# A change to a kernel

A Trainium2 kernel in raw Bass. Each change is traced through the code before it is run; then its result is given, and at the end why.

## The inputs

From the reference program:

~~~python
D_MODEL = 2048
BATCH = 1
SEQ = 256
DEPTH = 1
MEM_LEN = 256
EPS = 1e-6
POOL_WINDOWS = (2, 4, 8, 16)
POOL_GROUP_DIM = D_MODEL // 8
POOL_DIM = POOL_GROUP_DIM * len(POOL_WINDOWS)
HGRN_DK = 128
HGRN_DV = 128
HGRN_HEADS = D_MODEL // 256
HGRN_DIM = HGRN_HEADS * HGRN_DK
MIX_DIM = POOL_DIM + HGRN_DIM
IN_DIM = POOL_DIM + 4 * HGRN_DIM
CHUNK = 64
XATTN_HEADS = 4
XATTN_HEAD_DIM = D_MODEL // XATTN_HEADS
N_GROUPS = 4
EXPERTS_PER_GROUP = 4
N_EXPERTS = N_GROUPS * EXPERTS_PER_GROUP
TOP_K_INNER = 2
D_EXPERT = D_MODEL // 4
DEPTH_2 = 2
MIX_A = D_MODEL
MIX_B = D_MODEL
MIX = MIX_A + MIX_B
H_A = 8
DV_A = MIX_A // H_A
DK_A = DV_A // 2
QK_A = H_A * DK_A
H_B = 8
DB = MIX_B // H_B
CONV_W = 4
LRU_C = 8.0
SEG_SIZES = [2 * QK_A, MIX_A, MIX_A, MIX_A, H_A, H_A, MIX_B, MIX_B]
SPLIT_AT = [int(s) for s in np.cumsum(SEG_SIZES)[:-1]]
N_IN = int(sum(SEG_SIZES))
_drawn_inputs = setup_inputs
def setup_inputs(seed=0):
    out = dict(first_inputs(seed))
    for name, value in second_inputs(seed + 1).items():
        if name != "x":
            out[name + "_2"] = value
    return out
def setup_inputs(seed=0):
    import zlib
    import numpy as np
    out = dict(_drawn_inputs(seed))
    spreads = {}
    factors = {'norm_xattn': 3.342,
     'norm_mem': 5.196,
     'norm_ffn': 2.679,
     'i_bias_2': 49.152,
     'head_norm_g_2': 4.895,
     'b_a_2': 64.0,
     'b_x_2': 38.924,
     'final_g_2': 8.478}
    for name, (base, spread) in spreads.items():
        noise = np.random.default_rng([zlib.crc32(name.encode()), seed]).standard_normal(out[name].shape)
        drawn = base * np.exp(spread * noise) if base else spread * noise
        out[name] = __import__('jax').numpy.asarray(drawn.astype(out[name].dtype))
    for name, factor in factors.items():
        out[name] = (out[name] * factor).astype(out[name].dtype)
    return out
~~~

## The kernel

This version passes the check below. Parts that the changes do not touch are left out, as marked.

~~~python
from contextlib import ExitStack
import concourse.bass as bass
from concourse import mybir
ALU = mybir.AluOpType
ACT = mybir.ActivationFunctionType
AX = mybir.AxisListType
F32 = mybir.dt.float32
F32R = mybir.dt.float32r
I32 = mybir.dt.int32
U8 = mybir.dt.uint8
P = 128
S = 256
TT = S // P
D = 2048
KT = D // P
# ... lines 16 to 39 left out
        self.eng, self.sem, self.n = eng, sem, 0
# ... lines 41 to 46 left out
def vec_table():
# ... lines 48 to 55 left out
    tiles.append(at)
    at = 0
    for l in range(LAYERS):
        put(f"qk_conv{l}", 64)
        put(f"lru_conv{l}", 64)
        tiles.append(at)
# ... lines 62 to 64 left out
        tiles.append(at)
        at = 0
    return rows, tiles
def program(nc, t, out):
    with ExitStack() as ctx:
        def sb(name, shape, dt=F32):
            return ctx.enter_context(nc.sbuf_tensor(name, shape, dt))
        def sem(name):
            return ctx.enter_context(nc.semaphore(name))
        raw = sb("raw", [P, CHUNKS, 4, COLS])
        w_hi = sb("w_hi", [P, HSLOTS, 2, COLS], F32R)
        w_lo = sb("w_lo", [P, HSLOTS, 2, COLS], F32R)
        x = sb("x", [P, TT, D])
        a_hi = sb("a_hi", [P, KT, S], F32R)
        a_lo = sb("a_lo", [P, KT, S], F32R)
# ... lines 80 to 94 stand in the diff
        v_dram = nc.dram_tensor("mem_values", (XHEADS, P, TT * XD), F32).ap()
        pooled_dram = nc.dram_tensor("pooled_spill", (P, 8 * S), F32).ap()
        small_at = [0]
# ... lines 98 to 104 stand in the diff
        rstd = tiny(4).rearrange("p (e t) -> p e t", t=TT)
        neg_half = tiny(1)
        lb = tiny(8)
        omlb = tiny(8)
        lam_c = tiny(2 * 16).rearrange("p (l c) -> p l c", l=LAYERS)
        lam_p = tiny(2 * 16).rearrange("p (l c) -> p l c", l=LAYERS)
        lam_t = [tiny(2 * 16).rearrange("p (l c) -> p l c", l=LAYERS) for _ in range(6)]
        ss16 = tiny(16)
        rs16 = tiny(16)
        mx = tiny(2)
        nmx = tiny(2)
# ... lines 116 to 122 stand in the diff
        rden4 = tiny(4).rearrange("p (t h) -> p t h", t=TT)
        bn = tiny(4 * 6).rearrange("p (a b) -> p a b", a=4)
        mv4 = tiny(4 * 2).rearrange("p (a b) -> p a b", a=4)
        ve4 = tiny(4)
        rs4 = tiny(4)
        gate_bias = tiny(4)
        rt_l = tiny(40).rearrange("p (t c) -> p t c", t=TT)
        rt_rank = tiny(4)
        rt_m, rt_m2, rt_m3, rt_dm, rt_w, rt_w1, rt_w2, rt_pg = (tiny(2) for _ in range(8))
        rt_gd, rt_ge, rt_og, rt_sel, rt_t, rt_o1, rt_o2 = (
            tiny(8).rearrange("p (t c) -> p t c", t=TT) for _ in range(7))
        def sc(at, *shape):
            n = 1
            for s in shape:
                n *= s
            ap = SC[:, at:at + n]
            if len(shape) == 2:
                return ap.rearrange("p (a b) -> p a b", a=shape[0])
            if len(shape) == 3:
                return ap.rearrange("p (a b c) -> p a b c", a=shape[0], b=shape[1])
            return ap
        xf = x[:].rearrange("p t d -> p (t d)")
        row_stage = sc(0, 5, P)
        iota_s = SC[:, 640:768].bitcast(I32)
        iota_t = SC[:, 768:896].bitcast(I32)
# ... lines 148 to 153 stand in the diff
        vb = sc(6144, TT, 1024)
        scb = sc(8192, 3, HEADS, P)
# ... lines 156 to 173 left out
        probT = sc(8704, TT, S)
        gs = sc(2048, 4 * S)
# ... lines 176 to 182 stand in the diff
        xt_hi, xt_lo = ([tile[:, 4 + 4 * c:8 + 4 * c, :].rearrange("p k t -> p (k t)")
                         .rearrange("p (t c) -> p t c", t=TT) for c in range(SPLIT)]
# ... lines 185 to 202 left out
        w_if = sc(13328, KT, 16)
        vx = sc(4096, TT, 2, S + 1)
        so = sc(5136, TT, COLS)
        sz = sc(6160, TT, COLS)
# ... lines 207 to 213 stand in the diff
        gain_e = sc(2048, D)
        Dm = sc(12560, 2, 384)
# ... lines 216 to 276 left out
        rt_in = sem("rt_in")
# ... lines 278 to 296 left out
        hid_lo = sem("hid_lo")
        gain_in = sem("gain_in")
# ... lines 299 to 304 stand in the diff
        gates_ok = sem("gates_ok")
        xi_ok = sem("xi_ok")
# ... lines 307 to 313 left out
        y_ok = sem("y_ok")
        lru_hi = sem("lru_hi")
# ... lines 316 to 323 stand in the diff
        col_ok = sem("col_ok")
        bc_mm = sem("bc_mm")
# ... lines 326 to 340 left out
        xor_ok = sem("xor_ok")
# ... lines 342 to 390 left out
        MOE_READS = U["moe"] // 2 + PAIR_FREE
# ... lines 392 to 406 left out
        def _(sp):
# ... lines 408 to 449 left out
            sp.dma_start(w_rt[:, :, 0:4], rowview(t["router_group"][0])).then_inc(rt_in, 16)
            sp.dma_start(w_rt[:, :, 4:20], rowview(t["router_expert"][0])).then_inc(rt_in, 16)
# ... lines 452 to 470 left out
            for l in range(LAYERS):
                if l:
                    sp.wait_ge(mh_lo, 4 * l)
                sp.dma_start(w_if, w_in2[l][:, :, IG2:IG2 + 16]).then_inc(wif_in, 16)
# ... lines 475 to 506 left out
        def _(pe):
            nc.tensor.sem_inc(used, HALF_FREE)
            def mm_tokens(r, hi, lo, k, s, q, last, tiles=TT):
                for T in range(tiles):
                    o = pairs[:, r, T, :]
                    tok = slice(T * P, (T + 1) * P)
# ... lines 513 to 516 left out
            def mm_features(r, hi, lo, k, s, q, last):
                for f in range(4):
# ... lines 519 to 522 left out
                    nc.tensor.matmul(o, w_hi[:, s, q, fs], lo[:, k, :], start=False, stop=False,
                                     skip_group_check=True)
                    m = nc.tensor.matmul(o, w_lo[:, s, q, fs], hi[:, k, :], start=False, stop=last,
                                         skip_group_check=True)
# ... lines 527 to 584 left out
            unit(pair_count(U["u"]), H["u"], 0, mm_features, a_hi, a_lo, need=need,
                 hooks={i: (lambda c=i - 4: turn(1, c, xs_first)) for i in range(4, 8)})
# ... lines 587 to 589 left out
            def level(l):
# ... lines 591 to 598 left out
                for h in range(HEADS):
# ... lines 600 to 603 left out
                    for T in range(TT):
                        tok = slice(T * P, (T + 1) * P)
# ... lines 606 to 609 left out
            for j, name in enumerate(("i", "g")):
                for r in range(2):
                    l = 4 * j + 2 * r
                    hooks = {1: (lambda l=l: level(l)), 5: (lambda l=l + 1: level(l))}
                    if l == 0:
                        hooks[0] = lambda: level(-1)
                    unit(pair_count(U[name] + r), H[name] + r * HALVES, r, mm_tokens, a_hi, a_lo,
                         hooks=hooks)
# ... lines 618 to 650 left out
            unit(pair_count(U["mk"] + 1), H["mk"] + HALVES, 1, mm_features, b_hi, b_lo,
                 hooks={7: heads_turn})
            unit(pair_count(U["mk"] + 2), H["mk"] + 2 * HALVES, 0, mm_features, b_hi, b_lo,
                 hooks={7: pool_mix})
# ... lines 655 to 671 left out
            def turn_probs(j):
                pe.wait_ge(att_p, j + 1)
                for M in range(TT):
                    for T in range(TT):
                        m = nc.tensor.transpose(misc[:, 1, M * S + T * P:M * S + (T + 1) * P],
                                                prob[:, T, M * P:(M + 1) * P], ident[:])
# ... lines 678 to 688 left out
            for j in range(XHEADS):
                hooks = {}
                if j:
                    hooks = {3: (lambda j=j - 1: scores(j)), 5: (lambda j=j - 1: turn_probs(j)),
                             7: (lambda j=j - 1: attend(j))}
                unit(pair_count(U["wq"] + j), H["wq"] + j * HALVES, j % 2, mm_features, a_hi, a_lo,
                     need=ready(2) if j == 0 else {}, hooks=hooks)
            last = XHEADS - 1
            unit(pair_count(U["wo"]), H["wo"], 0, mm_tokens, b_hi, b_lo,
                 need={0: (att_lo, last), 6: (att_lo, XHEADS)},
                 hooks={1: lambda: scores(last), 3: lambda: turn_probs(last), 5: lambda: attend(last)})
            for r in range(1, 4):
                unit(pair_count(U["wo"] + r), H["wo"] + r * HALVES, r % 2, mm_tokens, b_hi, b_lo)
# ... lines 702 to 717 stand in the diff
                one = ones[:, 0:P]
                nc.tensor.matmul(misc[:, 1, 0:16], upto, chosen[:, 0, :], start=True, stop=True)
# ... lines 720 to 725 left out
            def experts(tiles):
                def mm_slots(r, hi, lo, k, s, q, last):
                    return mm_tokens(r, hi, lo, k, s, q, last, tiles=tiles)
                def gather(e, c):
                    if c == 0:
                        pe.wait_ge(pick_ok, e + 1)
                    for k in range(4):
                        for T in range(TT):
                            o = misc[:, 2 * (c % 2) + k // 2, (k % 2) * S:(k % 2) * S + tiles * P]
                            fs = slice(k * P, (k + 1) * P)
                            first, last = T == 0, T == TT - 1
                            if c < SPLIT:
                                to = pick_r[:, T, 0:tiles * P]
                                nc.tensor.matmul(o, xt_hi[c][:, T, fs], to, start=first, stop=False)
                                m = nc.tensor.matmul(o, xt_lo[c][:, T, fs], to, start=False, stop=last)
                            else:
                                m = nc.tensor.matmul(o, xs_all[:, c, T, fs], pick[:, T, 0:tiles * P],
# ... lines 743 to 780 left out
                unit(pc(U["moe0"]), H["moe0"], 0, mm_slots, a_hi, a_lo, need=filled(0),
                     hooks={6: first_turn})
                unit(pc(U["moe0"] + 1), H["moe0"] + HALVES, 1, mm_slots, a_hi, a_lo,
                     hooks=gather_hooks(1))
                with pe.Fori(0, EXPERTS - 1) as e:
# ... lines 786 to 788 left out
                    unit(e * 5 + MOE_READS, e * 24 + H["moe"], 0, mm_slots, a_hi, a_lo,
                         need=filled(e + 1),
                         hooks={4: lambda: scatter(e, e + MOE_READS), 7: next_turn})
# ... lines 792 to 819 left out
            def lru_gates(l, j, a):
# ... lines 821 to 825 left out
                for m_ in range(2):
                    for f in range(2):
                        for k in range(2):
                            m = nc.tensor.matmul(misc[:, 2 * m_ + a, f * S:(f + 1) * S],
                                                 w_ax[:, m_, 2 * a + k, f * P:(f + 1) * P],
                                                 xc[:, 2 * a + k, :], start=k == 0, stop=k == 1)
# ... lines 832 to 855 stand in the diff
                for g, r in enumerate((R_U, R_E)):
                    for T in range(TT):
                        m = nc.tensor.transpose(misc[:, 2, g * 16 + T * 8:g * 16 + T * 8 + 8],
                                                rowv[:, r, T * P:(T + 1) * P], ident[0:8, 0:8])
                m.then_inc(col_t, 1)
            def decay(l, j):
# ... lines 862 to 867 left out
                for a in range(2):
                    h = 2 * j + a
                    nc.tensor.matmul(misc[:, 0, a * S:(a + 1) * S], sel[:, h, :], rowv[:, R_M, :],
# ... lines 871 to 893 left out
            def turn_heads(l, j):
# ... lines 895 to 898 left out
                for k in range(4):
                    for T in range(TT):
                        m = nc.tensor.transpose(
                            misc[:, k // 2, (k % 2) * S + T * P:(k % 2) * S + (T + 1) * P],
                            hh[:, T, k * P:(k + 1) * P], ident[:])
                m.then_inc(hz_t, 1)
            for l in range(LAYERS):
                for c in range(4):
                    turn(4 + l, c, xs_late)
                for n in range(8):
                    hooks = {}
                    if n >= 2 and n % 2 == 0:
                        j = n // 2 - 1
                        hooks = {0: (lambda j=j: lru_gates(l, j, 0)), 2: (lambda j=j: lru_gates(l, j, 1))}
                    unit(pc(U[f"lru{l}"] + n), H[f"lru{l}"] + n * HALVES, n % 2, mm_features, a_hi,
                         a_lo, need=ready(4 + l) if n == 0 else {}, hooks=hooks)
                for n in range(4):
                    hooks = {}
                    if n == 0:
                        hooks = {0: lambda: lru_gates(l, 3, 0), 2: lambda: lru_gates(l, 3, 1)}
# ... lines 919 to 926 stand in the diff
                    for r in range(3):
                        n = 3 * j + r
                        hooks = {}
                        if r == 0:
                            hooks = {0: lambda: decay(l, j)}
                            if j:
                                hooks[5] = lambda: turn_heads(l, j - 1)
                        if r == 2:
                            hooks = {0: lambda: numerators(l, j)}
                        unit(pc(U[f"voz{l}"] + n), H[f"voz{l}"] + n * HALVES, n % 2, mm_tokens, a_hi,
                             a_lo, hooks=hooks)
                for n in range(4):
                    unit(pc(U[f"wa{l}"] + n), H[f"wa{l}"] + n * HALVES, n % 2, mm_tokens, b_hi, b_lo,
                         need={0: (mh_lo, 4 * l + 3), 6: (mh_lo, 4 * l + 4)} if n == 0 else {},
                         hooks={5: lambda: turn_heads(l, 3)} if n == 0 else {})
        @block.gpsimd
        def _(pool):
            step = Steps(pool, pool_s)
            g = nc.gpsimd
            step(g.memset(ident[:], 0.0))
            step.wait()
            g.affine_select(out=ident[:], in_=ident[:], compare_op=ALU.not_equal, fill=1.0, base=0,
                            pattern=[[-1, P]], channel_multiplier=1).then_inc(consts, 1)
            step(g.memset(causal[:], 0.0))
# ... lines 951 to 963 stand in the diff
                g.tensor_tensor(rstd[:, event % 2, :], var, neg_half.to_broadcast([P, TT]),
# ... lines 965 to 967 left out
            for j in range(2):
                copied(pool, U["u"] + j)
                for gg in range(2):
# ... lines 971 to 973 left out
                    while s < wdw:
                        g.tensor_copy(dst[:, :, 0:s], src[:, :, 0:s])
                        step(g.tensor_tensor(dst[:, :, s:S], src[:, :, s:S], src[:, :, 0:S - s],
                                             ALU.add))
# ... lines 978 to 984 left out
                    step(g.tensor_tensor(uu, dst, uu, ALU.subtract))
# ... lines 986 to 989 left out
            for l in range(LEVELS):
# ... lines 991 to 999 left out
                g.tensor_tensor(Xv[:, :, 0, :], av[:, :, 0, B - 1:B].to_broadcast([P, n, B]),
                                av[:, :, 0, :], ALU.subtract).then_inc(sub_p, 1)
# ... lines 1002 to 1008 left out
            g.iota(slot_i, pattern=[[1, S]], base=1, channel_multiplier=0).then_inc(slots_in, 1)
# ... lines 1010 to 1038 left out
        def _(act):
# ... lines 1040 to 1055 left out
            def half(count, load, i):
# ... lines 1057 to 1059 left out
                a.activation(w_hi[:, i % HSLOTS], raw[:, i // 2, 2 * (i % 2):2 * (i % 2) + 2, :],
                             ACT.Copy).then_inc(hi_done, 1)
# ... lines 1062 to 1173 left out
            a.activation(a_hi[:, 8:16, :], misc[:].rearrange("p b (f t) -> p (b f) t", f=2),
                         ACT.Identity, scale=col("hgrn_norm")).then_inc(m_hi, 1)
# ... lines 1176 to 1197 left out
            def q_copy(j):
                u = U["wq"] + j
                done("wq", j)
                read(a.activation(qh[:, j % 2].rearrange("p (f t) -> p f t", f=4), bank4(u),
                                  ACT.Copy), u)
# ... lines 1203 to 1209 left out
            def probs_back(j):
                act.wait_ge(att_t, j + 1)
                a.activation(probT, misc[:, 1].rearrange("p (m t) -> p m t", m=TT), ACT.Copy)\
                 .then_inc(att_pt, 1)
            def attended_hi(j):
                act.wait_ge(att_o, j + 1)
                a.activation(b_hi[:, 4 * j:4 * j + 4, :],
                             misc[:, 2:4].rearrange("p b (f t) -> p (b f) t", f=2), ACT.Copy)\
# ... lines 1218 to 1225 left out
            attended_hi(2)
            run(2); q_copy(3); run(1); soft_exp(3); run(2); probs_back(3); run(2); attended_hi(3)
# ... lines 1228 to 1233 stand in the diff
                split_hi(3, c, a_hi, "norm_ffn")
            for c in range(SPLIT):
                act.wait_ge(xs_ok, 13 + c)
                a.activation(xt_hi[c], xs_all[:, c], ACT.Copy).then_inc(xt_h, 1)
# ... lines 1238 to 1240 left out
            def hidden_hi(e):
                act.wait_ge(hid_mm, e + 1)
                a.activation(b_hi[:, 0:4, :].rearrange("p k t -> p (k t)"),
                             misc[:, 0:2].rearrange("p b c -> p (b c)"), ACT.Copy).then_inc(hid_hi, 1)
            def gathered_hi(e, c):
                act.wait_ge(picked, e * 4 + (c + 1))
                for k in range(4):
                    m = a.activation(a_hi[:, 4 * c + k, :],
                                     misc[:, 2 * (c % 2) + k // 2, (k % 2) * S:(k % 2 + 1) * S],
                                     ACT.Identity, scale=col("norm_ffn", 4 * c + k))
                m.then_inc(pick_hi, 1)
            def place_copy(e):
                act.wait_ge(place_mm, e + 1)
                a.activation(place.rearrange("p s t -> p (s t)"), misc[:, 2, :], ACT.Copy)\
# ... lines 1255 to 1299 left out
            def lru_unit(l, m_):
                todo = {i: [] for i in range(9)}
# ... lines 1302 to 1340 left out
                def y_hi(j):
                    act.wait_ge(y_ok, 4 * l + j + 1)
                    a.activation(b_hi[:, 4 * j:4 * j + 4, :], Zb, ACT.Copy).then_inc(lru_hi, 1)
# ... lines 1344 to 1348 left out
                if m_ <= 7 and m_ % 2 == 1:
                    todo[3].append(lambda: pad_copy(m_ // 2))
                if 9 <= m_ <= 12:
                    todo[3].append(lambda: pad_copy(4 + m_ - 9))
                if 2 <= m_ <= 8 and m_ % 2 == 0:
                    j = m_ // 2 - 1
                    todo[3].append(lambda: z_silu(j))
                    todo[4].append(lambda: sigmoids(j))
                    todo[6].append(lambda: exps(j))
                if 3 <= m_ <= 9 and m_ % 2 == 1:
                    j = (m_ - 3) // 2
                    todo[2].append(lambda: root(j))
                    todo[7].append(lambda: y_hi(j))
                if 10 <= m_ <= 13:
                    todo[1].append(lambda: qk_silu(m_ - 10))
                return todo
            def work(todo):
                for i in range(9):
                    for f in todo.get(i, []):
                        f()
                    if i < 8:
                        run(1)
            for l in range(LAYERS):
# ... lines 1372 to 1382 stand in the diff
                    step.wait()
                    step(a.activation(rowv[:, R_A, :], rowv[:, R_A, :], ACT.Exp, scale=-1.0))
# ... lines 1385 to 1390 stand in the diff
                def weights(j):
                    act.wait_ge(dm_ok, 4 * l + j + 1)
# ... lines 1393 to 1398 left out
                def v_copy(j):
# ... lines 1400 to 1402 left out
                    for T in range(TT):
                        m = a.activation(vx[:, T, :, 0:S],
                                         pairs[:, u % 2, T, :].rearrange("p (h v) -> p h v", h=2),
                                         ACT.Copy)
# ... lines 1407 to 1419 left out
                def head_hi(j):
                    act.wait_ge(hz_t, 4 * l + j + 1)
                    for k in range(4):
                        m = a.activation(b_hi[:, 4 * j + k, :],
                                         misc[:, k // 2, (k % 2) * S:(k % 2 + 1) * S],
                                         ACT.Identity, scale=col(f"head_norm{l}", 4 * j + k))
# ... lines 1426 to 1431 stand in the diff
                        todo[4].append(rows_2)
                    work(todo)
                for j in range(4):
                    todo = {4: [lambda: weights(j)]}
                    if j:
                        todo[3] = [lambda: z_copy(j - 1)]
                        todo[7] = [lambda: head_hi(j - 1)]
                    work(todo)
# ... lines 1440 to 1447 left out
        def _(dve):
# ... lines 1449 to 1455 left out
            def half(count, i):
                dve.wait_ge(hi_done, count)
                v.tensor_tensor(w_lo[:, i % HSLOTS], raw[:, i // 2, 2 * (i % 2):2 * (i % 2) + 2, :],
                                w_hi[:, i % HSLOTS].bitcast(F32), ALU.subtract).then_inc(lo_done, 1)
# ... lines 1460 to 1463 left out
            def split_lo(N, c, dst_hi, dst_lo, gain):
                n = 4 * N + c
                dve.wait_ge(n_hi, n + 1)
                for k in range(4):
                    m = v.scalar_tensor_tensor(
                        dst_lo[:, 4 * c + k, :], misc[:, 2 * (n % 2) + k // 2, (k % 2) * S:(k % 2 + 1) * S],
                        col(gain, 4 * c + k), dst_hi[:, 4 * c + k, :].bitcast(F32), ALU.mult, ALU.subtract)
                m.then_inc(n_lo, 1)
            def variance(event):
                dve.wait_ge(squares, event + 1)
                step(v.tensor_reduce(var, sq_part, AX.X, ALU.add))
                step.wait()
                v.tensor_scalar(var, var, 1.0 / D, EPS, ALU.mult, ALU.add).then_inc(var_ok, 1)
# ... lines 1477 to 1486 left out
                m.then_inc(xs_ok, 1)
# ... lines 1488 to 1494 stand in the diff
            step.wait()
            v.reciprocal(inv, inv).then_inc(inv_ok, 1)
# ... lines 1497 to 1503 stand in the diff
            m.then_inc(vecs_ok, 1)
# ... lines 1505 to 1507 left out
            v.tensor_tensor(lam_t[5][:, 0, 0:8], cols("lb0", 8), cols("lb1", 8), ALU.subtract)\
# ... lines 1509 to 1513 left out
            for c in range(2):
                split_lo(0, c, a_hi, a_lo, "norm_mix")
                scale_slice(0, 0, c + 2, x, xs_first)
            dve.wait_ge(lam_a, 1)
            v.tensor_scalar(lam_t[2], lam_t[1], 1.0, None, ALU.add).then_inc(lam_d, 1)
            for c in range(2, 4):
                split_lo(0, c, a_hi, a_lo, "norm_mix")
# ... lines 1521 to 1533 left out
            step(v.tensor_scalar(y_, y_, -1.0, None, ALU.add)); step.wait()
            dve.wait_ge(lb_sig, 1)
            step(v.tensor_scalar(t4, y_, 0.0, None, ALU.is_equal)); step.wait()
            step(v.tensor_tensor(y_, y_, t4, ALU.add)); step.wait()
# ... lines 1538 to 1541 left out
            step(v.tensor_tensor(ln_, ln_, t4, ALU.add)); step.wait()
            step(v.tensor_scalar(t5, lam_in, -1.0, 0.0, ALU.mult, ALU.max)); step.wait()
            step(v.tensor_tensor(ln_, ln_, t5, ALU.add)); step.wait()
# ... lines 1545 to 1615 left out
            v.tensor_scalar(ss16, ss16, 1.0 / P, EPS, ALU.mult, ALU.add).then_inc(o_ss, 1)
# ... lines 1617 to 1628 left out
            v.scalar_tensor_tensor(a_lo[:, 8:16, :].rearrange("p k t -> p (k t)"),
                                   misc[:].rearrange("p b c -> p (b c)"), col("hgrn_norm"),
                                   a_hi[:, 8:16, :].bitcast(F32).rearrange("p k t -> p (k t)"),
                                   ALU.mult, ALU.subtract).then_inc(m_lo, 1)
# ... lines 1633 to 1635 left out
            for k in range(8):
                m = v.scalar_tensor_tensor(a_lo[:, k, :], misc[:, k // 2, (k % 2) * S:(k % 2 + 1) * S],
                                           col("pool_scale", k), a_hi[:, k, :].bitcast(F32),
                                           ALU.mult, ALU.subtract)
# ... lines 1640 to 1642 left out
            def add_unit(name, j):
# ... lines 1644 to 1646 left out
                v.tensor_tensor(xs, pairs[:, u % 2], xs, ALU.add).then_inc(pair_read[u % 2], 1)
# ... lines 1648 to 1652 left out
            def renorm(N, event, gain, xs=xs_late):
# ... lines 1654 to 1656 left out
                for c in range(4):
                    split_lo(N, c, a_hi, a_lo, gain)
# ... lines 1659 to 1664 stand in the diff
                step.wait()
                v.tensor_scalar(nmx, mx, -XD ** -0.5, None, ALU.mult).then_inc(att_max, 1)
# ... lines 1667 to 1673 left out
            def attended_lo(j):
                dve.wait_ge(att_hi, j + 1)
                v.tensor_tensor(b_lo[:, 4 * j:4 * j + 4, :],
                                misc[:, 2:4].rearrange("p b (f t) -> p (b f) t", f=2),
                                b_hi[:, 4 * j:4 * j + 4, :].bitcast(F32), ALU.subtract)\
# ... lines 1679 to 1685 left out
                soft_max(j - 1); run(1); soft_norm(j - 1); run(3)
            attended_lo(2)
# ... lines 1688 to 1693 stand in the diff
                dve.wait_ge(rt_mm, 1)
                def s1(ins):
                    step(ins)
# ... lines 1697 to 1703 stand in the diff
                def first_max(dst, src, m):
                    s1(v.tensor_tensor(dst, src, b4(m.unsqueeze(2)), ALU.is_equal))
                    s1(v.tensor_tensor(dst, dst, b4_rank, ALU.mult))
                    s1(v.tensor_reduce(rt_m2, dst, AX.X, ALU.max))
                    s1(v.tensor_tensor(dst, dst, b4(rt_m2.unsqueeze(2)), ALU.is_equal))
                for i in range(4):
                    m = v.memset(rt_rank[:, i:i + 1], float(4 - i))
# ... lines 1711 to 1714 left out
                for g in range(4):
                    o = rt_og[:, :, g:g + 1].to_broadcast([P, TT, 4])
                    if g == 0:
                        s1(v.tensor_tensor(rt_sel, el[:, :, 0:4], o, ALU.mult))
                    else:
                        s1(v.tensor_tensor(rt_t, el[:, :, 4 * g:4 * g + 4], o, ALU.mult))
                        s1(v.tensor_tensor(rt_sel, rt_sel, rt_t, ALU.add))
                s1(v.tensor_reduce(rt_m, rt_sel, AX.X, ALU.max))
                first_max(rt_o1, rt_sel, rt_m)
                s1(v.tensor_scalar(rt_t, rt_o1, -1.0, 1.0, ALU.mult, ALU.add))
                s1(v.tensor_tensor(rt_sel, rt_sel, rt_t, ALU.mult))
                s1(v.tensor_scalar(rt_t, rt_o1, -3e38, None, ALU.mult))
                s1(v.tensor_tensor(rt_sel, rt_sel, rt_t, ALU.add))
                s1(v.tensor_reduce(rt_m3, rt_sel, AX.X, ALU.max))
                v.tensor_tensor(rt_dm, rt_m3, rt_m, ALU.subtract).then_inc(rt_x, 1)
# ... lines 1730 to 1770 left out
            def hidden_lo(e):
                dve.wait_ge(hid_hi, e + 1)
                v.tensor_tensor(b_lo[:, 0:4, :].rearrange("p k t -> p (k t)"),
                                misc[:, 0:2].rearrange("p b c -> p (b c)"),
                                b_hi[:, 0:4, :].bitcast(F32).rearrange("p k t -> p (k t)"),
                                ALU.subtract).then_inc(hid_lo, 1)
# ... lines 1777 to 1882 left out
            def one_minus_a2(l, j):
                dve.wait_ge(a2_ok, 4 * l + j + 1)
                v.scalar_tensor_tensor(Tb, Rb, 1.0, Tb, ALU.add, ALU.mult).then_inc(om_ok, 1)
# ... lines 1886 to 1895 left out
            def y_lo(l, j):
                n = 4 * l + j
                dve.wait_ge(lru_hi, n + 1)
                v.tensor_tensor(b_lo[:, 4 * j:4 * j + 4, :], Zb, b_hi[:, 4 * j:4 * j + 4, :].bitcast(F32),
                                ALU.subtract).then_inc(lru_lo, 1)
            def rows_v(l):
                dve.wait_ge(row_a, 2 * l + 1)
                def s1(ins):
                    step(ins)
                    step.wait()
# ... lines 1906 to 1917 left out
            def decays(l, j):
# ... lines 1919 to 1926 left out
                v.tensor_tensor(Dm[:, :, S:S + P], m2[:, :, P:S], cm, ALU.add).then_inc(dm_ok, 1)
# ... lines 1928 to 1936 left out
            def head_values(l, j):
                g = 4 * l + j
                def s1(ins):
                    step(ins)
                    step.wait()
# ... lines 1942 to 1960 left out
                v.tensor_scalar(ve4.unsqueeze(2), mv4[:, :, 1:2], EPS, None, ALU.add).then_inc(ve_ok, 1)
# ... lines 1962 to 1973 left out
            def head_lo(l, j):
                g = 4 * l + j
                dve.wait_ge(mh_hi, g + 1)
                for k in range(4):
                    m = v.scalar_tensor_tensor(b_lo[:, 4 * j + k, :],
                                               misc[:, k // 2, (k % 2) * S:(k % 2 + 1) * S],
                                               col(f"head_norm{l}", 4 * j + k),
                                               b_hi[:, 4 * j + k, :].bitcast(F32), ALU.mult, ALU.subtract)
                m.then_inc(mh_lo, 1)
            def work(todo):
                for i in range(9):
                    for f in todo.get(i, []):
# ... lines 1986 to 1988 left out
            for l in range(LAYERS):
                renorm(4 + l, 5 + l, f"norm{l}")
                for m_ in range(16):
                    todo = {i: [] for i in range(9)}
                    if m_ <= 7 and m_ % 2 == 1 or 9 <= m_ <= 12:
                        i = m_ // 2 if m_ <= 7 else m_ - 5
                        for f in range(4):
                            todo[4 + f].append(lambda f=f: conv_tile(l, i, f))
                    if 3 <= m_ <= 9 and m_ % 2 == 1:
                        j = (m_ - 3) // 2
# ... lines 1999 to 2010 stand in the diff
                        todo[1].append(lambda: rows_v(l))
                    if m_ == 14:
# ... lines 2013 to 2016 left out
                        todo[4].append(cols_out)
                    work(todo)
                for j in range(4):
                    todo = {3: [lambda: decays(l, j)], 6: [lambda: weigh(l, j)]}
                    if j:
                        todo[1] = [lambda: head_norms(l, j - 1)]
                        todo[4] = [lambda: head_gate(l, j - 1)]
                        todo[7] = [lambda: head_lo(l, j - 1)]
                    else:
                        todo[3].insert(0, lambda: add_unit(f"wb{l}", 3))
                    work(todo)
# ... lines 2028 to 2056 left out
~~~

## The check

Each version is built for the chip and then run in the instruction-level simulator with its race detector on. The run must end, and the outputs must be finite and agree with the reference within bounds. A version can fail by a data race, a semaphore race, a deadlock, NaN or inf, wrong values, a read of memory that it has not written, or a refusal by the build. The simulator fills memory that was never written with NaN and refuses most reads of bytes that still belong to an earlier tile.

## Change 1, to the kernel above

~~~diff
--- before.py
+++ after.py
@@ -80,15 +80,18 @@
         b_hi = sb("b_hi", [P, KT, S], F32R)
         b_lo = sb("b_lo", [P, KT, S], F32R)
         SC = sb("scratch", [P, 13584])
-        pick_r = sb("pick", [P, TT, S], F32R)
+        w_few = sb("w_few", [P, 2, 20 * KT + 20], F32R)
+        pick_r = w_few[:].rearrange("p w c -> p (w c)")[:, 0:TT * S].rearrange("p (t c) -> p t c", t=TT)
+        w_rout = w_few[:, :, 0:20 * KT].rearrange("p w (k c) -> p w k c", k=KT)
+        few_i = w_rout[:, :, :, 0:8]
+        few_f = w_few[:, :, 20:20 + 20 * KT].rearrange("p w (k c) -> p w k c", k=KT)[:, :, :, 12:20]
         rows_at, row_tiles = vec_table()
         vecs = sb("vecs", [P, len(row_tiles), P])
         ident = sb("ident", [P, P])
         causal = sb("causal", [P, P])
-        xor_f = sb("xor_f", [P, P])
         lvl_mask = sb("lvl_mask", [P, LEVELS - 1, P], U8)
         ones = sb("ones", [P, S])
-        small = sb("small", [P, 736])
+        small = sb("small", [P, 704])
         pairs = ctx.enter_context(nc.psum_tensor("pairs", [P, 2, TT, COLS], F32))
         misc = ctx.enter_context(nc.psum_tensor("misc", [P, 4, 512], F32))
         kT_dram = nc.dram_tensor("mem_keys", (XHEADS, P, 4 * S), F32).ap()
@@ -98,7 +101,7 @@
         def tiny(n):
             at = small_at[0]
             small_at[0] += n
-            assert small_at[0] <= 736
+            assert small_at[0] <= 704
             return small[:, at:at + n]
         sq_part = tiny(8).rearrange("p (t j) -> p t j", t=TT)
         var = tiny(2)
@@ -116,7 +119,6 @@
         psumv = tiny(2)
         rsum = tiny(2)
         comb = tiny(2 * EXPERTS).rearrange("p (t e) -> p t e", t=TT)
-        igfg = tiny(2 * 16).rearrange("p (t c) -> p t c", t=TT)
         uecol = tiny(4 * 8).rearrange("p (g t h) -> p g t h", g=2, t=TT)
         ucol, ecol = uecol[:, 0], uecol[:, 1]
         den4 = tiny(4).rearrange("p (t h) -> p t h", t=TT)
@@ -148,6 +150,7 @@
         iota_x = SC[:, 896:1024].bitcast(I32)
         iota_1 = SC[:, 1024:1024 + S].bitcast(I32)
         junk = SC[:, 1536:1536 + COLS]
+        xor_f = sc(1280, P)
         kb = sc(0, HEADS, S)
         ab = sc(2048, HEADS, S)
         qb = sc(4096, HEADS, S)
@@ -176,7 +179,7 @@
         hid = sc(3072, 4 * S)
         w_rt = sc(4096, KT, 20)
         gain_b = sc(6144, D)
-        pick = pick_r[:].bitcast(F32)
+        pick = pick_r.bitcast(F32)
         place = sc(512, TT, S)
         xs_all = sc(8192, 4, TT, COLS)
         SPLIT = 3
@@ -207,7 +210,7 @@
         Wd = sc(7184, 2, 384)
         scW = sc(7952, 2, 384)
         hh = sc(8720, TT, COLS)
-        row0 = 9744
+        row0 = 9712
         R_I, R_F, R_A, R_B, R_U, R_M, R_E = range(7)
         rowv = SC[0:8, row0:row0 + 7 * S].rearrange("p (a b) -> p a b", a=7)
         sel = SC[0:8, row0 + 7 * S:row0 + 7 * S + 8 * P].rearrange("p (h c) -> p h c", h=8)
@@ -299,6 +302,8 @@
         scaled = sem("scaled")
         wax_in = sem("wax_in")
         wif_in = sem("wif_in")
+        few_hi = sem("few_hi")
+        few_lo = sem("few_lo")
         xp_ok = sem("xp_ok")
         conv_ok = sem("conv_ok")
         gates_mm = sem("gates_mm")
@@ -316,8 +321,6 @@
         lru_lo = sem("lru_lo")
         qk_ok = sem("qk_ok")
         if_mm = sem("if_mm")
-        if_sb = sem("if_sb")
-        if_t = sem("if_t")
         row_a = sem("row_a")
         row_v = sem("row_v")
         col_t = sem("col_t")
@@ -702,16 +705,17 @@
             for c in range(4):
                 turn(3, c, xs_all)
             def route():
-                pe.wait_ge(rt_in, 32)
+                pe.wait_ge(few_lo, 1)
                 pe.wait_ge(n_lo, 16)
                 for T in range(TT):
                     tok = slice(T * P, (T + 1) * P)
                     for k in range(KT):
-                        nc.tensor.matmul(misc[:, 0, T * 20:(T + 1) * 20], a_hi[:, k, tok].bitcast(F32),
-                                         w_rt[:, k, :], start=k == 0, stop=False)
-                        m = nc.tensor.matmul(misc[:, 0, T * 20:(T + 1) * 20],
-                                             a_lo[:, k, tok].bitcast(F32), w_rt[:, k, :],
-                                             start=False, stop=k == KT - 1)
+                        nc.tensor.matmul(misc[:, 0, T * 40:T * 40 + 40].rearrange("p (w c) -> p w c", w=2),
+                                         a_hi[:, k, tok], w_rout[:, :, k, :], start=k == 0, stop=False,
+                                         skip_group_check=True)
+                        m = nc.tensor.matmul(misc[:, 0, T * 40:T * 40 + 20], a_lo[:, k, tok],
+                                             w_rout[:, 0, k, :], start=False, stop=k == KT - 1,
+                                             skip_group_check=True)
                 m.then_inc(rt_mm, 1)
             def ranks():
                 pe.wait_ge(chosen_ok, 1)
@@ -832,24 +836,14 @@
                 if a:
                     m.then_inc(gates_mm, 1)
             def if_gates(l):
-                pe.wait_ge(wif_in, 16 * (l + 1))
+                pe.wait_ge(few_lo, l + 2)
                 pe.wait_ge(gates_ok, 4 * (l + 1))
-                for T in range(TT):
-                    tok = slice(T * P, (T + 1) * P)
-                    for k in range(KT):
-                        nc.tensor.matmul(misc[:, 0, T * 16:(T + 1) * 16], a_hi[:, k, tok].bitcast(F32),
-                                         w_if[:, k, :], start=k == 0, stop=False)
-                        m = nc.tensor.matmul(misc[:, 0, T * 16:(T + 1) * 16],
-                                             a_lo[:, k, tok].bitcast(F32), w_if[:, k, :],
-                                             start=False, stop=k == KT - 1)
+                o = misc[0:40, 0, 0:S]
+                for k in range(KT):
+                    nc.tensor.matmul(o, w_few[:, 0, 20 * k:20 * k + 40], a_hi[:, k, :], start=k == 0, stop=False)
+                    nc.tensor.matmul(o, w_few[:, 0, 20 * k:20 * k + 40], a_lo[:, k, :], start=False, stop=False)
+                    m = nc.tensor.matmul(o, w_few[:, 1, 20 * k:20 * k + 40], a_hi[:, k, :], start=False, stop=k == KT - 1)
                 m.then_inc(if_mm, 1)
-            def if_turn(l):
-                pe.wait_ge(if_sb, l + 1)
-                for g in range(2):
-                    for T in range(TT):
-                        m = nc.tensor.transpose(misc[0:8, 1, g * S + T * P:g * S + (T + 1) * P],
-                                                igfg[:, T, 8 * g:8 * g + 8], ident[:])
-                m.then_inc(if_t, 1)
             def cols_turn(l):
                 pe.wait_ge(row_a, 2 * (l + 1))
                 pe.wait_ge(row_v, 2 * (l + 1))
@@ -919,8 +913,7 @@
                     unit(pc(U[f"qk{l}"] + n), H[f"qk{l}"] + n * HALVES, n % 2, mm_features, a_hi,
                          a_lo, hooks=hooks)
                 for n in range(4):
-                    hooks = {0: {1: lambda: if_gates(l), 5: lambda: if_turn(l)},
-                             1: {}, 2: {1: lambda: cols_turn(l)}, 3: {}}[n]
+                    hooks = {0: {1: lambda: if_gates(l)}, 1: {}, 2: {1: lambda: cols_turn(l)}, 3: {}}[n]
                     unit(pc(U[f"wb{l}"] + n), H[f"wb{l}"] + n * HALVES, n % 2, mm_tokens, b_hi, b_lo,
                          need={0: (lru_lo, 4 * (l + 1))} if n == 0 else {}, hooks=hooks)
                 for j in range(4):
@@ -951,13 +944,14 @@
             step.wait()
             g.affine_select(out=causal[:], in_=causal[:], compare_op=ALU.is_ge, fill=-1e30, base=0,
                             pattern=[[1, P]], channel_multiplier=-1).then_inc(consts, 1)
+            g.memset(w_few[:].bitcast(F32), 0.0)
             g.memset(neg_half, -0.5)
             g.memset(ones[:], 1.0).then_inc(consts, 1)
             g.iota(iota_s, pattern=[[0, P]], base=0, channel_multiplier=1)
             g.iota(iota_t, pattern=[[1, P]], base=0, channel_multiplier=0)
             g.iota(iota_1, pattern=[[1, S]], base=1, channel_multiplier=0).then_inc(consts, 1)
             pool.wait_ge(xor_ok, 1)
-            g.affine_select(out=xor_f[:], in_=xor_f[:], compare_op=ALU.is_gt, fill=0.0, base=0,
+            g.affine_select(out=xor_f, in_=xor_f, compare_op=ALU.is_gt, fill=0.0, base=0,
                             pattern=[[1, P]], channel_multiplier=-1).then_inc(consts, 1)
             def power(event):
                 pool.wait_ge(var_ok, event + 1)
@@ -1228,6 +1222,9 @@
             run(1)
             for j in range(3):
                 run(4); residual_squares("wo", j); run(4)
+                if j == 1:
+                    act.wait_ge(rt_in, 32)
+                    a.activation(w_rout[:, 0], w_rt, ACT.Copy).then_inc(few_hi, 1)
             residual_squares("wo", 3)
             squares_done()
             for c in range(4):
@@ -1372,11 +1369,11 @@
                 for c in range(4):
                     split_hi(4 + l, c, a_hi, f"norm{l}")
                 def rows_1():
-                    act.wait_ge(if_t, l + 1)
+                    act.wait_ge(if_mm, l + 1)
                     act.wait_ge(in_small, 16 * 4)
-                    a.activation(rowv[:, R_I, :], misc[0:8, 1, 0:S], ACT.Identity,
+                    a.activation(rowv[:, R_I, :], misc[0:8, 0, 0:S], ACT.Identity,
                                  bias=gate_bias[0:8, 2 * l:2 * l + 1])
-                    step(a.activation(rowv[:, R_F, :], misc[0:8, 1, S:2 * S], ACT.Identity,
+                    step(a.activation(rowv[:, R_F, :], misc[32:40, 0, 0:S], ACT.Identity,
                                       bias=gate_bias[0:8, 2 * l + 1:2 * l + 2]))
                     step.wait()
                     step(a.activation(rowv[:, R_A, :], rowv[:, R_F, :], ACT.Abs))
@@ -1385,6 +1382,12 @@
                     step.wait()
                     a.activation(rowv[:, R_A, :], rowv[:, R_A, :], ACT.Ln, bias=1.0)\
                      .then_inc(row_a, 1)
+                def few_weights():
+                    act.wait_ge(wif_in, 16 * (l + 1))
+                    if l:
+                        act.wait_ge(if_mm, l)
+                    a.activation(few_i[:, 0], w_if[:, :, 0:8], ACT.Copy)
+                    a.activation(few_f[:, 0], w_if[:, :, 8:16], ACT.Copy).then_inc(few_hi, 1)
                 def rows_2():
                     act.wait_ge(row_v, 2 * l + 1)
                     a.activation(rowv[:, R_E, :], rowv[:, R_F, :], ACT.Exp).then_inc(row_a, 1)
@@ -1426,6 +1429,8 @@
                     m.then_inc(mh_hi, 1)
                 for m_ in range(16):
                     todo = lru_unit(l, m_)
+                    if m_ == 10:
+                        todo[6].append(few_weights)
                     if m_ == 12:
                         todo[7].append(rows_1)
                     if m_ == 13:
@@ -1488,7 +1493,7 @@
             dve.wait_ge(consts, 4)
             step(v.tensor_tensor(iota_x, iota_s, iota_t, ALU.bitwise_xor))
             step.wait()
-            v.tensor_copy(xor_f[:], iota_x).then_inc(xor_ok, 1)
+            v.tensor_copy(xor_f, iota_x).then_inc(xor_ok, 1)
             for g, wdw in enumerate(POOL_WINDOWS):
                 m = v.tensor_scalar(inv[:, g, :], iota_1, float(wdw), None, ALU.min)
             step(m)
@@ -1497,7 +1502,7 @@
             variance(0)
             dve.wait_ge(consts, 5)
             for l in range(LEVELS - 1):
-                v.tensor_scalar(lvl_mask[:, l, :], xor_f[:], float(1 << l), None, ALU.is_ge)
+                v.tensor_scalar(lvl_mask[:, l, :], xor_f, float(1 << l), None, ALU.is_ge)
             dve.wait_ge(rows_t, 1)
             for i, n in enumerate(row_tiles):
                 m = v.tensor_copy(vecs[:, i, 0:n], misc[:, 0 if i < 4 else 1, (i % 4) * P:(i % 4) * P + n])
@@ -1659,6 +1664,9 @@
                     if c < 2:
                         scale_slice(N, event, c + 2, x, xs)
             renorm(2, 2, "norm_xattn")
+            def few_low():
+                dve.wait_ge(few_hi, 1)
+                v.tensor_tensor(w_rout[:, 1], w_rt, w_rout[:, 0].bitcast(F32), ALU.subtract)                 .then_inc(few_lo, 1)
             def soft_max(j):
                 dve.wait_ge(att_sc, j + 1)
                 step(v.tensor_reduce(mx, misc[:, 0].rearrange("p (t m) -> p t m", t=TT), AX.X, ALU.max))
@@ -1688,6 +1696,8 @@
             run(2); soft_max(3); run(1); soft_norm(3); run(4); attended_lo(3); run(1)
             for j in range(3):
                 run(3); add_unit("wo", j); run(5)
+                if j == 1:
+                    few_low()
             add_unit("wo", 3)
             renorm(3, 3, "norm_ffn", xs_all)
             def routing():
@@ -1697,7 +1707,9 @@
                     step.wait()
                 def b4(ap):
                     return ap.to_broadcast([P, TT, 4])
-                s1(v.tensor_copy(rt_l, misc[:, 0, 0:40].rearrange("p (t c) -> p t c", t=TT)))
+                r2 = misc[:, 0, 0:80].rearrange("p (t w c) -> p t w c", t=TT, w=2)
+                s1(v.tensor_copy(rt_l, r2[:, :, 0, :]))
+                s1(v.tensor_tensor(rt_l, r2[:, :, 1, :], rt_l, ALU.add))
                 gl, el = rt_l[:, :, 0:4], rt_l[:, :, 4:20]
                 s1(v.tensor_reduce(rt_m, gl, AX.X, ALU.max))
                 v.tensor_tensor(rt_gd, gl, b4(rt_m.unsqueeze(2)), ALU.subtract).then_inc(rt_x, 1)
@@ -1999,12 +2011,15 @@
                         todo[1].append(lambda: one_minus_a2(l, j))
                         todo[3].append(lambda: recur(l, j))
                         todo[8].append(lambda: y_lo(l, j))
-                    if m_ == 12:
-                        def if_out():
-                            dve.wait_ge(if_mm, l + 1)
-                            v.tensor_copy(igfg, misc[:, 0, 0:32].rearrange("p (t c) -> p t c", t=TT))\
-                             .then_inc(if_sb, 1)
-                        todo[3].append(if_out)
+                    if m_ == 10:
+                        def few_weights_lo():
+                            dve.wait_ge(few_hi, l + 2)
+                            v.tensor_tensor(few_i[:, 1], w_if[:, :, 0:8],
+                                            few_i[:, 0].bitcast(F32), ALU.subtract)
+                            v.tensor_tensor(few_f[:, 1], w_if[:, :, 8:16],
+                                            few_f[:, 0].bitcast(F32), ALU.subtract)\
+                             .then_inc(few_lo, 1)
+                        todo[7].append(few_weights_lo)
                     if m_ >= 13:
                         todo[3].append(lambda: add_unit(f"wb{l}", m_ - 13))
                     if m_ == 13:
~~~

### Trace

1. Hunks in order.
 - `pick_r` becomes a view of new `w_few` [P,2,340] F32R, with views `w_rout`, `few_i`, `few_f`. `xor_f` moves to SC[1280:1408]; `small` goes 736→704; `igfg` goes.
 - `row0` goes 9744→9712, moving `rowv` and `sel`.
 - Semaphores `few_hi`, `few_lo` come; `if_sb`, `if_t` go.
 - PE: `route` and `if_gates` are rewritten on misc bank 0; `if_turn` goes.
 - Pool: `w_few` memset, `xor_f` operand.
 - ACT: router rounding at wo j=1, `rows_1` sources, `few_weights` at m_=10.
 - DVE: `few_low`, two-part `rt_l`, `few_weights_lo`; `if_out` goes.

2. Views. `w_few` has 340 columns per half, 680 in all; `pick_r` takes flat 0:512, which is half 0 and 172 columns of half 1. `few_i` at k covers 20k..20k+7. `few_f` starts from column 20 and takes 12:20, so it covers 20k+32..20k+39. For k=0: 0..7 and 32..39. For k=7: 140..147 and 172..179. For k=15: 300..307 and 332..339, the last legal column. Modulo 20, `few_i` has residues 0..7 and `few_f` residues 12..19, so they never overlap.

3. `if_gates`: stationary `w_few[:, 0, 20k:20k+40]`, moving `a_hi[:, k, :]` of 256, output misc[0:40, 0, 0:256]. Output row r is stationary column r, so rows 0..7 are i of k and rows 32..39 are f of k. Rows 8..31 collect other columns, and nothing reads them. Could they hold NaN? `g.memset(w_few[:].bitcast(F32), 0.0)` fills all 680; router weights and pick values follow, all finite. The three products are hi·hi, hi·lo and lo·hi, with start at k=0 and stop at k=15. Only low·low is dropped.

4. Is the memset ordered before ACT's first write? It stands on Pool before `g.memset(ones[:], 1.0).then_inc(consts, 1)`. DVE waits for consts 4 and 5 before work that leads, through `n_lo` and many units, to ACT's copy at wo j=1. The Trainium skill calls each GPSIMD core's queue strict FIFO, and each core owns its own partitions, so a later full completion includes this fill.

5. Router chain. ACT waits `rt_in, 32` (two DMAs of 16), writes `w_rout[:, 0]` and sets few_hi=1; DVE waits 1, writes `w_rout[:, 1]` as w_rt minus hi and sets few_lo=1; PE waits few_lo 1. Could ACT hang because SP issues the router load late? The load's own gating and the pattern of other SP waits are left out; nothing printed makes it depend on wo j=2 or later.

6. `route`: T=0 writes columns 0:40, T=1 columns 40:80. The two-half moving operand is [P,2,20], matching the output. The a_lo product goes to the first 20 only. T=1's start clears the bank's bits after T=0 has finished, which the skill says leaves data intact. DVE copies half 0 to `rt_l`, then adds half 1 with one PSUM input and one SBUF input; `s1` waits between. Legal, and values sum correctly.

7. `pick` over `w_rout`: pick writes need routing results, and DVE's routing waits `rt_mm, 1`, which follows the last read of `w_rout`. In the other direction, `few_weights` for l=0 runs at m_=10, after layer units and splits that depend on the finished experts. Closed by that chain.

8. Layer counts. l=0: few_hi 1→2, DVE waits 2, few_lo 1→2, PE waits 2. l=1: ACT waits wif_in 32 and if_mm 1, few_hi→3, few_lo→3, PE waits 3. The increments serialize. ACT does this at m_=10 and PE needs it at wb n=0, unit 12, so no circle. The w_if reload waits `mh_lo, 4`, long after DVE's reads, which followed ACT's.

9. Bank 0. Before `if_gates`, PE waits `gates_ok, 4*(l+1)`, so the lru results are consumed. ACT waits `if_mm, l+1`, then reads partitions 0:8 and 32:40, quadrant-aligned. The next printed bank-0 writer, `decay`, follows `cols_turn`, which waits `row_a, 2*(l+1)`, so ACT has read. The removed waits on `if_sb`, `if_t` and, in `if_out`, `if_mm` guarded `igfg`, bank 1 and `if_out`'s read of bank 0, which goes too.

10. Row 32 into row 0: input starts at 32, output and bias at 0. An ACT operand carries its own start address, so a start shift is expressible. The skill's quadrant hang concerns VectorE with two SBUF inputs, not this.

11. `row0` = 9712. `hh = sc(8720, TT, COLS)` ends at 8720+1024 = 9744, with COLS 512. So SC[9712:9744] on partitions 0..7 is both R_I[0:32] and the last 32 columns of hh at T=1. Are both live together? R_I is written in `rows_1` at m_=12; `rows_v` follows on DVE. Printed later readers use R_F (`rows_2`), R_U and R_E (`cols_turn`) and R_M (`decay`); none reads R_I. hh is written only in the head work, after j=0's decay. For l=1, `rows_1` rewrites R_I after `head_hi(3)` waited for `hz_t`, set by PE's last read of hh. On the printed lines the overlap joins dead data with live data. The bodies of `rows_v` and `numerators` are left out.

12. `sel` now ends at 11504+1024 = 12528, below Dm at 12560. Which lru buffers border 9712 or 11504 is left out.

13. `xor_f` at 1280..1407 lies between iota_1's end (1280) and junk (1536). It is written after `consts, 4`, masked by Pool, then read into `lvl_mask`. kb covers it later, but needs projections that follow DVE's setup. The place of `inv` is left out.

14. Space: w_few 2720 bytes replaces pick 2048 (+672), xor_f goes (−512), small −128: net +32 bytes. The total cannot be formed from the printed constants. The 32 columns of `igfg` match the new assert of 704.

15. Weighing: the operands, counts and bank reuse close. The riskiest new access is the R_I/hh overlap, closed by the R_U, R_E and R_M readers and by `hz_t`. Remaining doubt lies in left-out scratch neighbours and in SP's order. A pass is forecast.

Verdict before the run: it passes the check (chance of passing: 69 in 100).

### Result

The version passed the check.

## Why change 1 passed

A near version read memory that it had not written, or went out of bounds:

~~~text
RuntimeError: Attempt to read data for sbuf tensor w_few (id: 15) accessed memory that's partially uninitialized
~~~

From that version to this one:

~~~diff
--- before.py
+++ after.py
@@ -945,4 +945,5 @@
             g.affine_select(out=causal[:], in_=causal[:], compare_op=ALU.is_ge, fill=-1e30, base=0,
                             pattern=[[1, P]], channel_multiplier=-1).then_inc(consts, 1)
+            g.memset(w_few[:].bitcast(F32), 0.0)
             g.memset(neg_half, -0.5)
             g.memset(ones[:], 1.0).then_inc(consts, 1)
~~~

The weak place is the stationary slice `w_few[:, 1, 20 * k:20 * k + 40]` in `if_gates`. At k=15 it reads columns 300 to 339 of the second half.

`few_low` fills 0 to 319 there through `w_rout[:, 1]`. `few_weights_lo` reaches 332 to 339 through `few_f`. `pick_r` covers only flat columns 0 to 511, which end at column 171 of that half. So columns 320 to 331 have no writer except `g.memset(w_few[:].bitcast(F32), 0.0)`. In the first half the same columns lie inside `pick_r`'s range, though the writer of `pick` is left out.

The near version differs by that memset alone. Its message, a read of `w_few` that is "partially uninitialized", fits these 12 columns. The message names no instruction, so the third matmul at k=15 is the likely reader.

The rule is the check's: a matmul's read of unwritten bytes fails, even where the results are discarded. Here columns 320 to 331 become output rows 20 to 31, while `rows_1` reads only rows 0:8 and 32:40. How stale bytes there would fare on a chip was not run.

The trace in hindsight. Step 3 decided it: it asked about the unread rows and closed them with the memset that the near version lacks. Step 4 supplied the order. Step 3 did not single out columns 320 to 331 of the second half, and it asked about NaN rather than an unwritten read. Step 15 named the `R_I`/`hh` overlap as riskiest, while the near run shows the memset to be decisive. Steps 5, 11, 12 and 13 rested partly on left-out lines; the pass settles in the simulator the `SP` order, the scratch neighbours and the overlap, and settles nothing about the chip.

To carry over. When a matmul's stationary slice is widened over columns whose results are discarded, list the writers of every column it reads, at the last k and in each half, and find the fill that covers the rest.
